# A change to a kernel

A Trainium2 kernel in raw Bass. Each change is traced through the code before it is run; then its result is given, and at the end why.

## The inputs

From the reference program:

~~~python
D_MODEL = 1024
BATCH = 1
SEQ = 256
DEPTH = 2
HEAD_DIM = 64
ROPE_THETA = 10000.0
EPS = 1e-6
F32 = jnp.float32
A_HEADS = 4
MOBA_BLOCK = 256
MOBA_TOPK = 3
MOBA_QCHUNK = 32
B_HEADS = 4
IDX_HEADS = 8
IDX_DIM = 64
DSA_TOPK_MAX = 256
DSA_QCHUNK = 64
C_HEADS = 4
C_VDIM = 2 * HEAD_DIM
DIFF_QCHUNK = 128
N_GROUPS = 4
EXPERTS_PER_GROUP = 8
N_EXPERTS = N_GROUPS * EXPERTS_PER_GROUP
EXPERT_TOPK = 2
D_EXPERT = 512
MOE_BLOCK = 256
A_W = A_HEADS * HEAD_DIM
B_W = B_HEADS * HEAD_DIM
C_QK_W = C_HEADS * HEAD_DIM
C_W = C_HEADS * C_VDIM
IN_SIZES = (A_W, A_W, A_W, B_W, B_W, B_W, IDX_HEADS * IDX_DIM, IDX_DIM, IDX_HEADS,
            C_QK_W, C_QK_W, C_QK_W, C_QK_W, C_W, D_MODEL, D_MODEL, D_MODEL)
D_IN = 3 * A_W + 3 * B_W + IDX_HEADS * IDX_DIM + IDX_DIM + IDX_HEADS + 4 * C_QK_W + C_W + 3 * D_MODEL
kernel_name = 'hybrid_moba_dsa_diffattn_hiermoe'
_drawn_inputs = setup_inputs
def setup_inputs(seed: int = 0) -> dict:
    key = jax.random.key(seed)
    ks = jax.random.split(key, 20)
    def nrm(k, shape, scale):
        return jax.random.normal(k, shape, F32) * scale
    return {
        'x': nrm(ks[0], (BATCH, SEQ, D_MODEL), 1.0),
        'norm_attn': 1.0 + nrm(ks[1], (DEPTH, D_MODEL), 0.02),
        'w_in': nrm(ks[2], (DEPTH, D_MODEL, D_IN), D_MODEL ** -0.5),
        'qk_gain': 1.0 + nrm(ks[3], (DEPTH, 6, HEAD_DIM), 0.02),
        'idx_k_gain': 1.0 + nrm(ks[4], (DEPTH, IDX_DIM), 0.02),
        'diff_lambda': nrm(ks[5], (DEPTH, 4, HEAD_DIM), 0.1),
        'diff_subln_gain': 1.0 + nrm(ks[6], (DEPTH, C_VDIM), 0.02),
        'w_proj_a': nrm(ks[7], (DEPTH, A_W, D_MODEL), A_W ** -0.5),
        'w_proj_b': nrm(ks[8], (DEPTH, B_W, D_MODEL), B_W ** -0.5),
        'w_proj_c': nrm(ks[9], (DEPTH, C_W, D_MODEL), C_W ** -0.5),
        'w_out': nrm(ks[10], (DEPTH, D_MODEL, D_MODEL), D_MODEL ** -0.5),
        'norm_ffn': 1.0 + nrm(ks[11], (DEPTH, D_MODEL), 0.02),
        'w_group': nrm(ks[12], (DEPTH, D_MODEL, N_GROUPS), D_MODEL ** -0.5),
        'b_group': nrm(ks[13], (DEPTH, N_GROUPS), 0.01),
        'w_router': nrm(ks[14], (DEPTH, D_MODEL, N_EXPERTS), D_MODEL ** -0.5),
        'b_router': nrm(ks[15], (DEPTH, N_EXPERTS), 0.01),
        'w_e_gate': nrm(ks[16], (DEPTH, N_EXPERTS, D_MODEL, D_EXPERT), D_MODEL ** -0.5),
        'w_e_up': nrm(ks[17], (DEPTH, N_EXPERTS, D_MODEL, D_EXPERT), D_MODEL ** -0.5),
        'w_e_down': nrm(ks[18], (DEPTH, N_EXPERTS, D_EXPERT, D_MODEL), D_EXPERT ** -0.5),
    }
def setup_inputs(seed=0):
    import zlib
    import numpy as np
    out = dict(_drawn_inputs(seed))
    spreads = {}
    factors = {'b_group': 8.101, 'b_router': 2.94}
    for name, (base, spread) in spreads.items():
        noise = np.random.default_rng([zlib.crc32(name.encode()), seed]).standard_normal(out[name].shape)
        drawn = base * np.exp(spread * noise) if base else spread * noise
        out[name] = jnp.asarray(drawn.astype(out[name].dtype))
    for name, factor in factors.items():
        out[name] = (out[name] * factor).astype(out[name].dtype)
    return out
~~~

## The kernel

This version passes the check below. Parts that the changes do not touch are left out, as marked.

~~~python
from contextlib import ExitStack
import concourse.bass as bass
from concourse import mybir
P = 128
T = 256
NT = T // P
D = 1024
KD = D // P
DEPTH = 2
HD = 64
EPS = 1e-6
SCALE = HD ** -0.5
NHEAD = 4
IDX_HEADS = 8
TOPK = min(256, T // 4)
CV = 2 * HD
# ... lines 17 to 19 left out
FE = 512
KF = FE // P
# ... lines 22 to 28 stand in the diff
QKV = GATES // W
MIX_RING = 4
MIX_SLABS = FULL + 1 + 4
QUARTERS = 4 * MIX_SLABS
QW = KD * W // 4
QBUFS = 4
LEAD = QBUFS - 1
# ... lines 36 to 41 stand in the diff
QA, VA, QB, VB, QI, KI, WI, Q1, K1, VC = 0, 512, 768, 1280, 1536, 2048, 2112, 2120, 2632, 3144
GROUPS = [
# ... lines 44 to 47 left out
    (Q1, 1, 8, 4, 17, 5),
# ... lines 49 to 55 stand in the diff
T_CHUNKS = 13
T_GROUP = [(0, 4), (4, 4), (8, 4), (12, 1), (0, 4), (4, 4)]
MAPS = [("idx", t, T_QI + 2 * g, None) for t in range(NT) for g in range(2)]
# ... lines 59 to 63 left out
UNIT_OF = {}
# ... lines 65 to 67 left out
UNITS = len(UNIT_OF)
V_OF = {"A": VA, "B": VB, "C2": VC}
O_OF = {"A": 0, "B": 256, "C2": 512}
def _order():
    steps = []
    def piece(*chunks):
        steps.extend(("quarter", 4 * s + 2 * half + i) for s, half in chunks for i in range(2))
    def step(*names):
        steps.extend(names)
# ... lines 77 to 80 left out
    piece((3, 0), (3, 1))
    step(("turn", 1))
    piece((4, 0), (4, 1))
# ... lines 84 to 101 stand in the diff
    step(("turn", 5), ("scores", 8))
    piece((10, 0))
    step(("scores", 9))
# ... lines 105 to 115 left out
def trunk(nc, x, norm_attn, w_in, qk_gain, idx_k_gain, diff_lambda, diff_subln_gain, w_proj_a,
          w_proj_b, w_proj_c, w_out, norm_ffn, w_group, b_group, w_router, b_router,
          w_e_gate, w_e_up, w_e_down, c_square, c_rope, c_causal, c_row, c_lam, out):
    F = mybir.dt.float32
    FR = mybir.dt.float32r
# ... lines 121 to 124 left out
    AX = mybir.AxisListType
    ctx = ExitStack()
    with ctx:
        def sb(name, shape, dt=F):
            return ctx.enter_context(nc.sbuf_tensor(name, shape, dt))
        def sem(name):
            return ctx.enter_context(nc.semaphore(name))
        ring = [sb(f"ring{k}", [P, KD * W]) for k in range(MIX_RING)]
        w_hi = nc.alloc_sbuf_tensor_at("w_hi", [P, QBUFS, QW], FR, offset=nc.sbuf_base)
# ... lines 134 to 155 stand in the diff
        causal = sb("causal", [P, NT, T])
        row = sb("row", [P, 72])
        iota64, limits = row[:, 0:64], row[:, 64:67]
        lamc = sb("lamc", [P, DEPTH, 2])
# ... lines 160 to 165 left out
        subln = sb("subln", [P, CV])
        eps = sb("eps", [P, 1])
# ... lines 168 to 170 left out
        hss = sb("hss", [P, NT, NSUM])
        hrt = sb("hrt", [P, NT, NSUM])
        hrs = sb("hrs", [P, NT, NSUM])
        wis = sb("wis", [P, NT, IDX_HEADS])
        m8 = sb("m8", [P, 8])
        mx = sb("mx", [P, 2, NHEAD])
# ... lines 177 to 185 stand in the diff
        lg = sb("lg", [P, NT, NR])
# ... lines 187 to 227 left out
        bank = [ctx.enter_context(nc.psum_tensor(f"bank{b}", [P, 512], F)) for b in range(8)]
# ... lines 229 to 231 left out
        slab_loaded = [sem(f"slab_loaded{k}") for k in range(RING)]
        slab_credit = sem("slab_credit")
# ... lines 234 to 242 left out
        lo_done = sem("lo_done")
        quarter_mm = sem("quarter_mm")
        in_mm = sem("in_mm")
        in_evac = sem("in_evac")
        sums_ready = sem("sums_ready")
        roots_ready = sem("roots_ready")
        rotated = sem("rotated")
        qkT_mm = sem("qkT_mm")
        qkT_act = sem("qkT_act")
        map_mm = sem("map_mm")
        relu_done = sem("relu_done")
# ... lines 254 to 259 left out
        probT_dve = sem("probT_dve")
# ... lines 261 to 266 stand in the diff
        oT_mm = sem("oT_mm")
        oT_hi = sem("oT_hi")
        oT_lo = sem("oT_lo")
        branch_used = sem("branch_used")
        mT_mm = sem("mT_mm")
        mT_hi = sem("mT_hi")
        mT_lo = sem("mT_lo")
# ... lines 274 to 283 left out
        pick_ready = sem("pick_ready")
# ... lines 285 to 308 left out
        def count_of(eng, passes):
            return eng.snap(passes, min_val=0, max_val=4 * DEPTH)
# ... lines 311 to 322 stand in the diff
        @block.sync
        def _(sp):
# ... lines 325 to 331 left out
            with sp.Fori(0, DEPTH) as L:
# ... lines 333 to 347 left out
                w_in_v = w_in[L, :, :].rearrange("(p c) n -> p c n", c=KD)
# ... lines 349 to 355 stand in the diff
                    if n < FULL:
                        sp.dma_start(slab, w_in_v[:, :, W * n:W * n + W]).then_inc(slab_loaded[k], 16)
                    elif n == FULL:
                        sp.dma_start(ring[k][:, 0:KD * TAIL].rearrange("q (c n) -> q c n", c=KD),
                                     w_in_v[:, :, FULL * W:D_IN]).then_inc(slab_loaded[k], 16)
                    elif n < FULL + 3:
                        h = n - FULL - 1
                        for w, a, b in ((w_proj_a, 0, 2), (w_proj_b, 2, 4), (w_proj_c, 4, 8)):
                            sp.dma_start(slab[:, a:b, :],
                                         w[L, :, :].rearrange("(c p) n -> p c n", p=P)[:, :, h * W:h * W + W]).then_inc(slab_loaded[k], 16)
                    else:
# ... lines 367 to 393 stand in the diff
            sp.dma_start(out_view, xres[:, :, :]).then_inc(stored, 16)
            sp.wait_ge(stored, 16)
        @block.tensor
        def _(pe):
# ... lines 398 to 400 left out
            with pe.Fori(0, DEPTH) as L:
# ... lines 402 to 416 left out
                def quarter(n):
# ... lines 418 to 420 left out
                    for t in range(NT):
# ... lines 422 to 425 left out
                        for c in range(2):
                            k = 2 * qc + c
                            mm = parts(bank[t][:, 0:w], n, h_hi[:, k, P * t:P * t + P], h_lo[:, k, P * t:P * t + P],
                                       w * c, w, k == 0, k == KD - 1)
                        if t == 0 and qc == 3:
# ... lines 431 to 438 stand in the diff
                            mm.then_inc(oT_mm, 1)
                turned = [0]
# ... lines 441 to 446 stand in the diff
                            src = ki2[:, t, :] if g == 3 else qkv[:, t, col:col + P]
# ... lines 448 to 456 stand in the diff
                        pe.wait_ge(relu_done, NIDX * L + NIDX)
# ... lines 458 to 502 left out
                def branch_quarter(n):
                    h, qc = (n - BRANCH0) // 4, n % 4
                    r = 3 * h + min(qc, 2)
                    pe.wait_ge(lo_done, QUARTERS * L + n + 1)
# ... lines 507 to 512 stand in the diff
                                       W * c, W, c == 0 and qc < 3, c == 1 and qc != 2)
                    mm.then_inc(quarter_mm, 1)
# ... lines 515 to 521 left out
                def out_quarter(n):
# ... lines 523 to 526 left out
                    for t in range(NT):
                        for h in range(2):
                            mm = parts(bank[4 + 2 * t + h][:, :], n, m_hi[:, t, k, :], m_lo[:, t, k, :], W * h, W, k == 0, k == KD - 1)
                        if t == 0 and k == KD - 1:
# ... lines 531 to 537 stand in the diff
                for n in range(BRANCH0 + 6, OUT0):
                    branch_quarter(n)
                out_quarter(OUT0)
# ... lines 541 to 559 left out
                nc.tensor.matmul(bank[5][:, 2 * NE:3 * NE], ones, chosen[:, 0, :], start=True, stop=False)
# ... lines 561 to 570 stand in the diff
                                                      start=t == 0, stop=t == NT - 1)
                            if c % 4 == 3:
# ... lines 573 to 585 stand in the diff
                            mm = nc.tensor.transpose(bank[6][:, P * t:P * t + P], pickw[:, t, :], ident)
                        mm.then_inc(pickwT_mm, 1)
                        pe.wait_ge(hid_ready, pairs + 1)
                        for c in range(KF):
                            mm = nc.tensor.transpose(bank[4 + c // 2][:, P * (c % 2):P * (c % 2) + P], hid[:, c, :], ident)
# ... lines 591 to 597 stand in the diff
                                pe.wait_ge(pickwT_ready, pairs + 1)
                            for c in range(KF):
                                if h == 0 and c == 2:
# ... lines 601 to 607 stand in the diff
                                        mm.then_inc(slab_credit, 1)
                        for h in range(2):
                            pe.wait_ge((y_act, y_dve)[h], pairs + 1)
                            for t in range(NT):
# ... lines 612 to 617 stand in the diff
            act.sem_inc(in_evac, NT)
            act.wait_ge(consts_in, 96)
            passes = counter(act, "act")
            with act.Fori(0, DEPTH) as L:
                p0 = count_of(act, passes)
                pairs0 = p0 * PAIRS
                def norm(n):
                    for t in range(NT):
                        if n == 1:
                            act.wait_ge(x_mixed, 4 * L + 2 * t + 2)
                        nc.scalar.activation(xs_flat[:, t, :], xres[:, t, :], ACT.Square, accum_out=ssq[:, t:t + 1]).then_inc(squared, 1)
                        act.wait_ge(squared, NT * (NORMS * L + n) + t + 1)
                        nc.scalar.activation(rt[:, t:t + 1], ssq[:, t:t + 1], ACT.Sqrt, bias=eps[:, 0:1], scale=1.0 / D).then_inc(rooted, 1)
                    act.wait_ge(rstd_ready, NORMS * L + n + 1)
                    nc.scalar.activation(xs[:, 0, :, :].rearrange("q c p -> q p c"), xres[:, 0, :].rearrange("q (p c) -> q p c", c=KD),
                                         ACT.Copy, scale=rstd[:, 0:1]).then_inc(xs_act, 1)
                def split_hi(n):
                    wait_mix_slab(act, n // 4, L, pairs0)
                    if n >= QBUFS:
                        act.wait_ge(quarter_mm, QUARTERS * L + n - QBUFS + 1)
# ... lines 638 to 646 stand in the diff
# ... lines 647 to 649 left out
                def chunk_out(s, t):
# ... lines 651 to 655 left out
                    src = bank[t]
                    if (s, t) == (11, 0):
                        wait_apart(act, rotated, NGROUPS * (L + 1))
                    if s < QKV:
                        nc.scalar.activation(qkv[:, t, W * s:W * s + w], src[:, 0:w], ACT.Copy).then_inc(in_evac, 1)
# ... lines 661 to 673 stand in the diff
                def turn(g):
# ... lines 675 to 680 left out
                def scores(m):
# ... lines 682 to 694 left out
                    for h in range(NHEAD):
                        p = sprob[m % 2][h][:, 0:nk]
                        mm = nc.scalar.activation(p, p, ACT.Exp, bias=nb[:, m % 2, h:h + 1],
                                                  scale=SCALE, accum_out=den[:, m % 2, h:h + 1])
                    mm.then_inc(exp_done, 1)
                def values(m):
                    kind, t, _, _ = MAPS[m]
# ... lines 702 to 729 stand in the diff
                act.wait_ge(edif_ready, L + 1)
                nc.scalar.activation(eexp[:, :], edif[:, :], ACT.Exp).then_inc(eexp_ready, 1)
                wait_apart(act, routed, L + 1)
                n_pass = act.value_load(npass[0:1, 0:1], min_val=1, max_val=4)
# ... lines 734 to 740 stand in the diff
                        act.wait_ge(hidT_mm, 2 * pairs + 1)
                        nc.scalar.activation(hidT[:, 0:2, :].rearrange("q c s -> q (c s)"), bank[4][:, 0:2 * P], ACT.Copy).then_inc(hidT_act, 1)
                        act.wait_ge(down_mm, pairs + 1)
# ... lines 744 to 758 left out
        def _(dve):
# ... lines 760 to 767 left out
            dve.sem_inc(x_dve, 1)
            passes = counter(dve, "dve")
            with dve.Fori(0, DEPTH) as L:
                p0 = count_of(dve, passes)
                pairs0 = p0 * PAIRS
                dve.wait_ge(smalls_in, 16 * SMALLS * (L + 1))
                def norm(n, gain):
                    for t in range(NT):
                        dve.wait_ge(rooted, NT * (NORMS * L + n) + t + 1)
                        last = v.reciprocal(rstd[:, t:t + 1], rt[:, t:t + 1])
                    last.then_inc(rstd_ready, 1)
                    dve.drain()
                    v.tensor_scalar(xs[:, 1, :, :].rearrange("q c p -> q p c"), xres[:, 1, :].rearrange("q (p c) -> q p c", c=KD),
                                    rstd[:, 1:2], None, ALU.mult).then_inc(xs_dve, 1)
                    for t in range(NT):
                        for h in range(2):
                            dve.wait_ge(hT_mm, 4 * (NORMS * L + n) + 2 * t + h + 1)
                            src = bank[4 + 2 * t + h][:, :].rearrange("q (c s) -> q c s", c=4)
                            dst = (h_hi, hnT)[n][:, 4 * h:4 * h + 4, P * t:P * t + P]
                            last = v.tensor_tensor(dst, src, gain[:, 4 * h:4 * h + 4].unsqueeze(2).broadcast_to([P, 4, P]), ALU.mult)
                            if n == 0:
                                dve.drain()
                                for c in range(4):
                                    k = 4 * h + c
                                    last = v.scalar_tensor_tensor(out=h_lo[:, k, P * t:P * t + P], in0=src[:, c, :], scalar=gain[:, k:k + 1],
                                                                  in1=h_hi[:, k, P * t:P * t + P].bitcast(F), op0=ALU.mult, op1=ALU.subtract)
                            last.then_inc(hT_ready, 1)
# ... lines 795 to 803 left out
                for n in range(2):
                    v.tensor_tensor_reduce(xs_flat[:, n, 0:HD], dlam[:, 2 * n, :], dlam[:, 2 * n + 1, :], 1.0, 0.0, ALU.mult, ALU.add,
# ... lines 806 to 827 stand in the diff
# ... lines 828 to 843 left out
                    dve.sem_inc(rotated, 1)
                for g in range(4):
# ... lines 846 to 857 stand in the diff
                    dve.wait_ge(relu_done, NIDX * L + m + 1)
                    for h in range(NHEAD):
# ... lines 860 to 867 left out
                def select(t):
                    nk = P * (t + 1)
                    v.tensor_tensor(left[t][:, 0:nk], score[t][:, 0:nk], causal[:, t, 0:nk], ALU.add)
                    dve.drain()
                    for _ in range(TOPK // 8):
                        v.max(m8[:, :], left[t][:, 0:nk])
                        dve.drain()
                        v.match_replace(left[t][:, 0:nk], m8[:, :], left[t][:, 0:nk], TAKEN)
                        dve.drain()
                    v.tensor_scalar(picked[t][:, 0:nk], left[t][:, 0:nk], 2 * NEG, NEG, ALU.is_gt, ALU.mult)
                    dve.drain()
                    v.tensor_tensor(picked[t][:, 0:nk], picked[t][:, 0:nk], causal[:, t, 0:nk], ALU.add)
                    dve.drain()
# ... lines 881 to 899 left out
                def finish(m):
# ... lines 901 to 910 left out
                    sq = pairs_of_heads[m % 2].rearrange("q g (h k) -> q g h k", h=2)[:, :, :, 0:CV]
# ... lines 912 to 930 stand in the diff
                    if kind == "C2":
# ... lines 932 to 946 left out
# ... lines 947 to 969 stand in the diff
                            m = merged[:, t, W * h:W * h + W]
                            last = v.tensor_tensor(m, m, branch[:, t, :], ALU.add)
                    last.then_inc(branch_used, 1)
# ... lines 973 to 981 stand in the diff
                    else:
                        dve.wait_ge(quarter_mm, QUARTERS * (L + 1))
# ... lines 984 to 1060 left out
                with dve.Fori(0, n_pass) as ps:
                    one_hot(0)
                    with dve.Fori(0, PAIRS) as i:
                        pairs = dve.snap((p0 + ps) * PAIRS + i)
                        for h in range(2):
# ... lines 1066 to 1072 stand in the diff
                        dve.wait_ge(hidT_mm, 2 * pairs + 2)
# ... lines 1074 to 1080 stand in the diff
                    dve.drain()
                dve.sem_inc(smalls_free, 1)
# ... lines 1083 to 1110 left out
def kernel(**inputs):
# ... lines 1112 to 1121 left out
    for name, a in arrays.items():
        args.append(nc.dram_tensor(name, a.shape, _mybir.dt.from_np(a.dtype), kind="ExternalInput").ap())
    args.append(nc.dram_tensor("out", (1, T, D), _mybir.dt.float32, kind="ExternalOutput").ap())
# ... lines 1125 to 1127 left out
~~~

## The check

Each version is built for the chip and then run in the instruction-level simulator with its race detector on. The run must end, and the outputs must be finite and agree with the reference within bounds. A version can fail by a data race, a semaphore race, a deadlock, NaN or inf, wrong values, a read of memory that it has not written, or a refusal by the build. The simulator fills memory that was never written with NaN and refuses most reads of bytes that still belong to an earlier tile.

## Change 1, to the kernel above

~~~diff
--- before.py
+++ after.py
@@ -22,7 +22,7 @@
 NR = NG + NE
 D_IN = 6728
 GATES = D_IN - 3 * D
-RING = 6
+RING = 8
 W = 512
 FULL = D_IN // W
 TAIL = D_IN - FULL * W
@@ -36,6 +36,10 @@
 BRANCH0 = 4 * (FULL + 1)
 OUT0 = BRANCH0 + 8
 PAIRS = NE // 2
+PAIR_SLABS = 6
+BODY = 4
+BODIES = PAIRS // BODY
+ROUNDS = BODY * PAIR_SLABS // RING
 SLOTS = 64
 NEG = -1e30
 TAKEN = -3e38
@@ -49,7 +53,7 @@
     (K1, 1, 8, 5, 25, 6),
 ]
 NGROUPS = len(GROUPS)
-NORMED = [g for g, group in enumerate(GROUPS) if group[4] is not None]
+ROOTS = [0, 1, 3, 4]
 NSUM = 33
 NSETS = 8
 T_QA, T_KA, T_QB, T_KB, T_QI, T_KI, T_Q1, T_Q2, T_K1, T_K2 = 0, 2, 4, 6, 8, 12, 0, 2, 4, 6
@@ -84,18 +88,18 @@
     step(("turn", 2), ("roots", 3))
     piece((5, 0))
     step(("turn", 3), ("scores", 0), ("scores", 1), ("scores", 2), ("scores", 3))
-    piece((5, 1), (6, 0))
-    step(("scores", 4))
-    piece((6, 1))
+    piece((5, 1))
+    step(("lambda",), ("scores", 4))
+    piece((6, 0))
     step(("values", 4), ("scores", 5))
-    piece((7, 0))
+    piece((6, 1), (7, 0))
     step(("values", 5), ("scores", 6))
     piece((7, 1))
     step(("values", 6), ("scores", 7))
     piece((8, 0))
-    step(("values", 7), ("roots", 4))
+    step(("values", 7))
     piece((8, 1))
-    step(("roots", 5))
+    step(("roots", 4))
     piece((9, 0))
     step(("turn", 4))
     piece((9, 1))
@@ -134,22 +138,26 @@
         ring.append(sb("ring4", [P, KD * W]))
         w_lo = nc.alloc_sbuf_tensor_at("w_lo", [P, QBUFS, QW], FR, offset=nc.sbuf_base)
         ring.append(sb("ring5", [P, KD * W]))
+        ring.append(nc.alloc_sbuf_tensor_at("ring6", [P, KD * W], F, offset=nc.sbuf_base))
+        h_hi = sb("h_hi", [P, KD, T], FR)
+        h_lo = sb("h_lo", [P, KD, T], FR)
+        SPARE = NT * GATES - KD * W
+        ring.append(nc.alloc_sbuf_tensor_at("ring7", [P, KD * W], F, offset=nc.sbuf_base + 4 * SPARE))
         qkv = sb("qkv", [P, NT, GATES])
         gates = sb("gates", [P, NT, 3 * D])
         xres = sb("xres", [P, NT, D])
         m_lo = nc.alloc_sbuf_tensor_at("m_lo", [P, NT, KD, P], FR, offset=nc.sbuf_base)
         xs = sb("xs", [P, NT, KD, P])
         xs_flat = xs[:, :, :, :].rearrange("q t c p -> q t (c p)")
-        h_hi = sb("h_hi", [P, KD, T], FR)
-        h_lo = sb("h_lo", [P, KD, T], FR)
         m_hi = nc.alloc_sbuf_tensor_at("m_hi", [P, NT, KD, P], FR, offset=nc.sbuf_base)
         qkT = sb("qkT", [P, T_CHUNKS, T])
         gcos = gates[:, :, 2048:2560].rearrange("q t (g d) -> q t g d", g=NSETS)
         gsin = gates[:, :, 2560:3072].rearrange("q t (g d) -> q t g d", g=NSETS)
         gain_b = gates[:, 1, 1600:1600 + 7 * HD].rearrange("q (g d) -> q g d", g=7)
-        merged = qkv[:, :, 0:D]
-        branch = qkv[:, :, D:D + W]
-        hnT = qkv[:, 0, 3 * W:3 * W + KD * T].rearrange("q (c t) -> q c t", c=KD)
+        qkv_flat = qkv[:, :, :].rearrange("q t n -> q (t n)")
+        merged = qkv_flat[:, 0:2 * D].rearrange("q (t n) -> q t n", t=NT)
+        branch = qkv_flat[:, 2 * D:2 * D + 2 * W].rearrange("q (t n) -> q t n", t=NT)
+        hnT = qkv_flat[:, 0:KD * T].rearrange("q (c t) -> q c t", c=KD)
         square = sb("square", [P, 3, P])
         ident, tri, ones = square[:, 0, :], square[:, 1, :], square[:, 2, :]
         rope = sb("rope", [P, 2, NT, HD])
@@ -177,9 +185,9 @@
         nb = sb("nb", [P, 2, NHEAD])
         den = sb("den", [P, 2, NHEAD])
         rden = sb("rden", [P, 2, NHEAD])
-        oss = sb("oss", [P, NHEAD])
-        ort = sb("ort", [P, NHEAD])
-        ors = sb("ors", [P, NHEAD])
+        oss = sb("oss", [P, NT, NHEAD])
+        ort = sb("ort", [P, NT, NHEAD])
+        ors = sb("ors", [P, NT, NHEAD])
         ldot = sb("ldot", [P, 2])
         lexp = sb("lexp", [P, 2])
         nlam = sb("nlam", [P, 1])
@@ -261,6 +269,7 @@
         pv_mm = sem("pv_mm")
         o_ready = sem("o_ready")
         oss_ready = sem("oss_ready")
+        heads_ready = sem("heads_ready")
         ort_ready = sem("ort_ready")
         ldot_ready = sem("ldot_ready")
         lexp_ready = sem("lexp_ready")
@@ -311,12 +320,14 @@
         def wait_apart(eng, signal, value):
             eng.wait_ge(signal, value)
             eng.sem_inc(past_wait, 1)
-        MIX_LOADS = (6, 6, 5, 5, 0, 0)
+        MIX_LOADS = (5, 5, 6, 6, 0, 0, 0, 0)
         def slot_of(n):
-            return (n + 2) % MIX_RING
+            return n % MIX_RING
+        def pair_slab(j, k):
+            return (PAIR_SLABS * j + k) % RING, (PAIR_SLABS * j + k) // RING
         def wait_mix_slab(eng, n, L, pairs0):
             eng.wait_ge(slab_loaded[slot_of(n)],
-                        16 * (MIX_LOADS[slot_of(n)] * L + pairs0 + n // MIX_RING + 1 + (2 if n >= FULL + 1 and slot_of(n) < 2 else 0)))
+                        16 * (MIX_LOADS[slot_of(n)] * L + pairs0 + n // MIX_RING + 1 + (2 if n // 2 == (FULL + 1) // 2 else 0)))
         def score_bank(m):
             return 6 if m in (1, 3) else 2
         block = ctx.enter_context(nc.Block())
@@ -349,7 +360,7 @@
                 for n in range(MIX_SLABS):
                     k = slot_of(n)
                     if n < MIX_RING:
-                        sp.wait_ge(slab_credit, 6 * pairs0 + k + 1)
+                        sp.wait_ge(slab_credit, PAIR_SLABS * pairs0 + k + 1)
                     else:
                         sp.wait_ge(lo_done, QUARTERS * L + 4 * (n - MIX_RING + 1))
                     slab = ring[k][:, :].rearrange("q (c n) -> q c n", c=KD)
@@ -367,27 +378,30 @@
                         h = n - FULL - 3
                         sp.dma_start(ring[k][:, :].rearrange("q (c n) -> q c n", c=4),
                                      w_out[L, D // 2 * h:D // 2 * h + D // 2, :].rearrange("(c p) n -> p c n", p=P)).then_inc(slab_loaded[k], 16)
-                def load_expert(k, i):
+                def load_expert(pair, j, k):
                     w = (w_e_gate, w_e_up, w_e_down)[k // 2]
-                    sp.dma_start(ring[k][:, :], w[L, 2 * i + k % 2, :, :].rearrange("(p c) n -> p (c n)", p=P)).then_inc(slab_loaded[k], 16)
-                def load_pair(pairs, i):
-                    for k in range(RING):
-                        sp.wait_ge(slab_credit, 6 * pairs + k + 1)
-                        load_expert(k, i)
-                for k in range(MIX_RING):
-                    sp.wait_ge(lo_done, QUARTERS * L + 4 * (MIX_SLABS - MIX_RING + k + 1))
-                    load_expert(k, 0)
-                for k in range(MIX_RING, RING):
-                    sp.wait_ge(quarter_mm, QUARTERS * (L + 1))
-                    load_expert(k, 0)
-                with sp.Fori(1, PAIRS) as i:
-                    load_pair(pairs0 + i, i)
+                    slot = pair_slab(j, k)[0]
+                    sp.dma_start(ring[slot][:, :], w[L, 2 * pair + k % 2, :, :].rearrange("(p c) n -> p (c n)", p=P)).then_inc(slab_loaded[slot], 16)
+                def load_body(pairs, b, first=0):
+                    for n in range(first, BODY * PAIR_SLABS):
+                        sp.wait_ge(slab_credit, PAIR_SLABS * (pairs + BODY * b) + n + 1)
+                        load_expert(BODY * b + n // PAIR_SLABS, n // PAIR_SLABS, n % PAIR_SLABS)
+                for slot, signal, value in ((7, oT_mm, 4 * (L + 1)),
+                                            (2, lo_done, QUARTERS * L + OUT0 - 4), (3, lo_done, QUARTERS * L + OUT0),
+                                            (6, quarter_mm, QUARTERS * L + OUT0),
+                                            (0, lo_done, QUARTERS * L + OUT0 + 4), (1, lo_done, QUARTERS * (L + 1)),
+                                            (4, quarter_mm, QUARTERS * (L + 1)), (5, quarter_mm, QUARTERS * (L + 1))):
+                    sp.wait_ge(signal, value)
+                    load_expert(slot // PAIR_SLABS, slot // PAIR_SLABS, slot % PAIR_SLABS)
+                load_body(pairs0, 0, RING)
+                with sp.Fori(1, BODIES) as b:
+                    load_body(pairs0, b)
                 wait_apart(sp, routed, L + 1)
                 n = sp.value_load(npass[0:1, 0:1], min_val=1, max_val=4)
                 with sp.If(n > 1):
                     with sp.Fori(1, n) as more:
-                        with sp.Fori(0, PAIRS) as i:
-                            load_pair(pairs0 + more * PAIRS + i, i)
+                        with sp.Fori(0, BODIES) as b:
+                            load_body(pairs0 + more * PAIRS, b)
                 sp.reg_add(passes, passes, n)
             sp.wait_ge(x_act, DEPTH)
             sp.wait_ge(x_dve, DEPTH + 1)
@@ -431,8 +445,8 @@
                             mm.then_inc(in_mm, 1)
                     mm.then_inc(quarter_mm, 1)
                 def heads():
-                    pe.wait_ge(o_ready, UNITS * (L + 1))
-                    for t in range(NT):
+                    for t in range(NT):
+                        pe.wait_ge(heads_ready, NT * L + t + 1)
                         for h in range(2):
                             for j in range(4):
                                 mm = nc.tensor.transpose(bank[4 + 2 * t + h][:, P * j:P * j + P], xs[:, t, 4 * h + j, :], ident)
@@ -441,6 +455,8 @@
                 def turn(g):
                     pe.wait_ge(rotated, NGROUPS * L + g + 1)
                     k0, nk = T_GROUP[g]
+                    if turned[0]:
+                        pe.wait_ge(qkT_act, (NGROUPS * NT) * L + turned[0])
                     for t in range(NT):
                         for j in range(nk):
                             col = GROUPS[g][0] + P * j
@@ -448,9 +464,9 @@
                             mm = nc.tensor.transpose(bank[4 + t][:, P * j:P * j + P], src, ident)
                         mm.then_inc(qkT_mm, 1)
                     turned[0] += NT
-                    pe.wait_ge(qkT_act, NGROUPS * NT * L + turned[0])
                 def scores(m):
                     kind, t, tq, tk = MAPS[m]
+                    pe.wait_ge(qkT_act, NGROUPS * NT * L + turned[0])
                     if 2 <= m < NIDX:
                         pe.wait_ge(relu_done, NIDX * L + m - 1)
                     elif m == NIDX:
@@ -507,6 +523,8 @@
                     if r >= 2 and qc < 3:
                         pe.wait_ge(branch_used, 6 * L + r - 1)
                     for t in range(NT):
+                        if n == BRANCH0:
+                            pe.wait_ge(oT_lo, 4 * L + 2 * t + 2)
                         for c in range(2):
                             k = 2 * qc + c
                             mm = parts(bank[2 * (r % 2) + t][:, :], n, h_hi[:, k, P * t:P * t + P], h_lo[:, k, P * t:P * t + P],
@@ -531,7 +549,6 @@
                             mm.then_inc(out_mm, 1)
                     mm.then_inc(quarter_mm, 1)
                 pe.wait_ge(in_evac, NT * ((FULL + 1) * (L + 1)) + NT)
-                pe.wait_ge(oT_lo, 4 * (L + 1))
                 for n in range(BRANCH0, BRANCH0 + 6):
                     branch_quarter(n)
                 turn_merged(0)
@@ -561,10 +578,13 @@
                 nc.tensor.matmul(bank[5][:, 2 * NE:3 * NE], ones, chosen[:, 1, :], start=False, stop=True).then_inc(rank_mm, 1)
                 wait_apart(pe, routed, L + 1)
                 n_pass = pe.value_load(npass[0:1, 0:1], min_val=1, max_val=4)
-                with pe.Fori(0, n_pass) as ps:
-                    with pe.Fori(0, PAIRS) as i:
-                        pairs = pe.snap((p0 + ps) * PAIRS + i)
-                        pe.wait_ge(pick_ready, (p0 + ps) * (PAIRS + 1) + i + 1)
+                def pair_steps(ps, b, j, pairs):
+                        def loaded(k):
+                            slot, times = pair_slab(j, k)
+                            pe.wait_ge(slab_loaded[slot], 16 * (MIX_LOADS[slot] * (L + 1) + ROUNDS * (BODIES * (p0 + ps) + b) + times + 1))
+                        def slab(k):
+                            return ring[pair_slab(j, k)[0]]
+                        pe.wait_ge(pick_ready, (p0 + ps) * (PAIRS + 1) + BODY * b + j + 1)
                         for c in range(KD):
                             for t in range(NT):
                                 mm = nc.tensor.matmul(bank[6 + c // 4][:, P * (c % 4):P * (c % 4) + P], xs[:, t, c, :], pick[:, t, :],
@@ -573,13 +593,13 @@
                                 mm.then_inc(gather_mm, 1)
                         for m in range(2):
                             for k in (2 * m, 2 * m + 1):
-                                pe.wait_ge(slab_loaded[k], 16 * (MIX_LOADS[k] * (L + 1) + pairs + 1))
+                                loaded(k)
                             for c in range(KD):
                                 if m == 0 and c % 4 == 0:
                                     pe.wait_ge(xgT_ready, 2 * pairs + c // 4 + 1)
                                 for e in range(2):
                                     mm = nc.tensor.matmul(bank[4 + m][SLOTS * e:SLOTS * e + SLOTS, :], xgT[:, c, SLOTS * e:SLOTS * e + SLOTS],
-                                                          ring[2 * m + e][:, W * c:W * c + W], start=c == 0, stop=c == KD - 1)
+                                                          slab(2 * m + e)[:, W * c:W * c + W], start=c == 0, stop=c == KD - 1)
                                     if c == KD - 1:
                                         mm.then_inc(slab_credit, 1)
                         for t in range(NT):
@@ -591,7 +611,7 @@
                             if c % 2 == 1:
                                 mm.then_inc(hidT_mm, 1)
                         for k in (4, 5):
-                            pe.wait_ge(slab_loaded[k], 16 * (pairs + 1))
+                            loaded(k)
                         pe.wait_ge(hidT_act, pairs + 1)
                         for h in range(2):
                             if h == 1:
@@ -601,7 +621,7 @@
                                     pe.wait_ge(hidT_dve, pairs + 1)
                                 for e in range(2):
                                     mm = nc.tensor.matmul(bank[7 - h][SLOTS * e:SLOTS * e + SLOTS, :], hidT[:, c, SLOTS * e:SLOTS * e + SLOTS],
-                                                          ring[4 + e][:, D * c + W * h:D * c + W * h + W], start=c == 0, stop=c == KF - 1)
+                                                          slab(4 + e)[:, D * c + W * h:D * c + W * h + W], start=c == 0, stop=c == KF - 1)
                                     if c == KF - 1 and h == 0 and e == 1:
                                         mm.then_inc(down_mm, 1)
                                     if c == KF - 1 and h == 1:
@@ -612,6 +632,10 @@
                                 mm = nc.tensor.matmul(bank[2 * t + h][:, :], pickwT[:, t, :], ysb[:, W * h:W * h + W],
                                                       start=False, stop=True, skip_group_check=True)
                         mm.then_inc(combined, 1)
+                with pe.Fori(0, n_pass) as ps:
+                    with pe.Fori(0, BODIES) as b:
+                        for j in range(BODY):
+                            pair_steps(ps, b, j, pe.snap((p0 + ps) * PAIRS + BODY * b + j))
                 pe.reg_add(passes, passes, n_pass)
         @block.scalar
         def _(act):
@@ -638,9 +662,9 @@
                     w = QW if n // 4 != FULL else 2 * TAIL
                     nc.scalar.activation(w_hi[:, n % QBUFS, 0:w], ring[slot_of(n // 4)][:, w * (n % 4):w * (n % 4) + w], ACT.Copy).then_inc(hi_done, 1)
                 act.wait_ge(x_dve, L + 1)
+                norm(0)
                 for n in range(LEAD):
                     split_hi(n)
-                norm(0)
                 def quarter(n):
                     if n + LEAD < QUARTERS:
                         split_hi(n + LEAD)
@@ -661,13 +685,13 @@
                     elif s == QKV:
                         v = GATES - QKV * W
                         nc.scalar.activation(qkv[:, t, W * s:GATES], src[:, 0:v], ACT.Copy)
-                        nc.scalar.activation(gates[:, t, 0:W - v], src[:, v:W], ACT.Sigmoid).then_inc(in_evac, 1)
+                        nc.scalar.activation(gates[:, t, 0:W - v], src[:, v:W], ACT.Tanh, scale=0.5).then_inc(in_evac, 1)
                     else:
-                        nc.scalar.activation(gates[:, t, W * s - GATES:W * s - GATES + w], src[:, 0:w], ACT.Sigmoid).then_inc(in_evac, 1)
+                        nc.scalar.activation(gates[:, t, W * s - GATES:W * s - GATES + w], src[:, 0:w], ACT.Tanh, scale=0.5).then_inc(in_evac, 1)
                 def roots(g):
                     _, sets, per, _, h0, _ = GROUPS[g]
-                    nh = sets * per
-                    act.wait_ge(sums_ready, len(NORMED) * L + NORMED.index(g) + 1)
+                    nh = sets * per if g < 4 else NSUM - h0
+                    act.wait_ge(sums_ready, len(ROOTS) * L + ROOTS.index(g) + 1)
                     nc.scalar.activation(hrt[:, :, h0:h0 + nh], hss[:, :, h0:h0 + nh], ACT.Sqrt,
                                          bias=eps[:, 0:1], scale=1.0 / HD).then_inc(roots_ready, 1)
                 turned = [0]
@@ -702,28 +726,31 @@
                     u = UNIT_OF[m]
                     act.wait_ge(probT_mm, 9 * L + (3 * u) // 2 + 1)
                     nc.scalar.activation(probT[u][:, 0, :, :].rearrange("q h t -> q (h t)"), bank[4][:, :], ACT.Copy).then_inc(probT_act, 1)
-                    if kind == "C2":
-                        act.wait_ge(oss_ready, 2 * L + t + 1)
-                        nc.scalar.activation(ort[:, :], oss[:, :], ACT.Sqrt, bias=eps[:, 0:1], scale=1.0 / CV).then_inc(ort_ready, 1)
+                    if (kind, t) == ("C2", NT - 1):
+                        act.wait_ge(oss_ready, NT * (L + 1))
+                        nc.scalar.activation(ort[:, :, :], oss[:, :, :], ACT.Sqrt, bias=eps[:, 0:1], scale=1.0 / CV).then_inc(ort_ready, 1)
                 def heads():
                     pass
-                act.wait_ge(ldot_ready, L + 1)
-                nc.scalar.activation(lexp[:, :], ldot[:, :], ACT.Exp).then_inc(lexp_ready, 1)
+                def exp_lambda():
+                    act.wait_ge(ldot_ready, L + 1)
+                    nc.scalar.activation(lexp[:, :], ldot[:, :], ACT.Exp).then_inc(lexp_ready, 1)
                 for what, *which in ORDER:
-                    {"quarter": quarter, "roots": roots, "turn": turn, "scores": scores, "values": values, "heads": heads}[what](*which)
-                def out_hi(signal_in, value, dst, src, signal_out):
+                    {"quarter": quarter, "roots": roots, "turn": turn, "scores": scores, "values": values, "lambda": exp_lambda, "heads": heads}[what](*which)
+                def out_hi(signal_in, value, dst, src, scale, signal_out):
                     act.wait_ge(signal_in, value)
-                    nc.scalar.activation(dst, src[:, :].rearrange("q (j s) -> q j s", j=4), ACT.Copy).then_inc(signal_out, 1)
+                    nc.scalar.activation(dst, src[:, :].rearrange("q (j s) -> q j s", j=4), ACT.Copy, scale=scale).then_inc(signal_out, 1)
                 for t in range(NT):
+                    if t == 1:
+                        split_hi(BRANCH0 + LEAD)
                     for h in range(2):
-                        out_hi(oT_mm, 4 * L + 2 * t + h + 1, h_hi[:, 4 * h:4 * h + 4, P * t:P * t + P], bank[4 + 2 * t + h], oT_hi)
+                        out_hi(oT_mm, 4 * L + 2 * t + h + 1, h_hi[:, 4 * h:4 * h + 4, P * t:P * t + P], bank[4 + 2 * t + h], 1.0, oT_hi)
                 for n in range(BRANCH0, QUARTERS):
-                    if n + LEAD < QUARTERS:
+                    if BRANCH0 < n < QUARTERS - LEAD:
                         split_hi(n + LEAD)
                     if n in (BRANCH0 + 5, OUT0 + 1):
                         h = (n - BRANCH0) // 8
                         for t in range(NT):
-                            out_hi(mT_mm, 4 * L + 2 * h + t + 1, m_hi[:, t, 4 * h:4 * h + 4, :], bank[(6, 0)[h] + t], mT_hi)
+                            out_hi(mT_mm, 4 * L + 2 * h + t + 1, m_hi[:, t, 4 * h:4 * h + 4, :], bank[(6, 0)[h] + t], 0.5, mT_hi)
                 norm(1)
                 act.wait_ge(gsub_ready, L + 1)
                 nc.scalar.activation(gexp[:, :, :], gsub[:, :, :], ACT.Exp).then_inc(gexp_ready, 1)
@@ -734,7 +761,7 @@
                 with act.Fori(0, n_pass) as ps:
                     with act.Fori(0, PAIRS) as i:
                         pairs = act.snap((p0 + ps) * PAIRS + i)
-                        act.wait_ge(slab_credit, 6 * (pairs0 + ps * PAIRS + i) + RING + 2)
+                        act.wait_ge(slab_credit, PAIR_SLABS * pairs + RING + 2)
                         nc.scalar.activation(sg, bank[4][:, :], ACT.Silu).then_inc(silu_done, 1)
                         act.wait_ge(pickwT_mm, pairs + 1)
                         nc.scalar.activation(pickwT.rearrange("q t s -> q (t s)"), bank[6][:, 0:T], ACT.Copy).then_inc(pickwT_ready, 1)
@@ -806,22 +833,32 @@
                                            ldot[:, n:n + 1])
                 dve.drain()
                 dve.sem_inc(ldot_ready, 1)
+                def sum_squares(g):
+                    col, sets, per, _, h0, _ = GROUPS[g]
+                    nh = sets * per
+                    w = HD * nh
+                    for t in range(NT):
+                        v.tensor_tensor(xs_flat[:, t, W:W + w], qkv[:, t, col:col + w], qkv[:, t, col:col + w], ALU.mult)
+                    dve.drain()
+                    for t in range(NT):
+                        v.tensor_reduce(hss[:, t, h0:h0 + nh], xs_flat[:, t, W:W + w].rearrange("q (h d) -> q h d", h=nh), AX.X, ALU.add)
+                    dve.drain()
                 def rotate(g):
                     col, sets, per, set0, h0, last = GROUPS[g]
                     nh = sets * per
                     w = HD * nh
                     wait_apart(dve, in_evac, NT * ((FULL + 1) * L + last + 1) + NT)
                     if h0 is not None:
-                        for t in range(NT):
-                            v.tensor_tensor(xs_flat[:, t, W:W + w], qkv[:, t, col:col + w], qkv[:, t, col:col + w], ALU.mult)
-                        dve.drain()
-                        for t in range(NT):
-                            v.tensor_reduce(hss[:, t, h0:h0 + nh], xs_flat[:, t, W:W + w].rearrange("q (h d) -> q h d", h=nh), AX.X, ALU.add)
-                        dve.drain()
-                        dve.sem_inc(sums_ready, 1)
-                        dve.wait_ge(roots_ready, len(NORMED) * L + NORMED.index(g) + 1)
-                        v.reciprocal(hrs[:, :, h0:h0 + nh], hrt[:, :, h0:h0 + nh])
-                        dve.drain()
+                        if g != 5:
+                            sum_squares(g)
+                            if g == 4:
+                                wait_apart(dve, in_evac, NT * ((FULL + 1) * L + GROUPS[5][5] + 1) + NT)
+                                sum_squares(5)
+                            dve.sem_inc(sums_ready, 1)
+                            nr = nh if g < 4 else NSUM - h0
+                            dve.wait_ge(roots_ready, len(ROOTS) * L + ROOTS.index(g) + 1)
+                            v.reciprocal(hrs[:, :, h0:h0 + nr], hrt[:, :, h0:h0 + nr])
+                            dve.drain()
                         for t in range(NT):
                             q = qkv[:, t, col:col + w].rearrange("q (h d) -> q h d", h=nh)
                             v.tensor_tensor(q, q, hrs[:, t, h0:h0 + nh].unsqueeze(2).broadcast_to([P, nh, HD]), ALU.mult)
@@ -846,12 +883,6 @@
                     rotate(g)
                 for t in range(NT):
                     v.tensor_scalar(wis[:, t, :], qkv[:, t, WI:WI + IDX_HEADS], IDX_HEADS ** -0.5, None, ALU.mult)
-                dve.wait_ge(lexp_ready, L + 1)
-                v.tensor_tensor(nlam[:, :], lexp[:, 1:2], lexp[:, 0:1], ALU.subtract)
-                dve.drain()
-                v.tensor_tensor(nlam[:, :], nlam[:, :], lamc[:, bass.ds(L, 1), 0:1].rearrange("q a b -> q (a b)"), ALU.subtract)
-                v.tensor_tensor(subln[:, :], subln[:, :], lamc[:, bass.ds(L, 1), 1:2].rearrange("q a b -> q (a b)").broadcast_to([P, CV]), ALU.mult)
-                dve.drain()
                 for m in range(NIDX):
                     _, t, _, _ = MAPS[m]
                     nk = P * (t + 1)
@@ -912,19 +943,21 @@
                     dst4 = dst.rearrange("q (g h) d -> q g h d", g=2)
                     v.tensor_tensor(sq, dst4, dst4, ALU.mult)
                     dve.drain()
-                    v.tensor_reduce(oss[:, :].rearrange("q (g h) -> q g h", g=2), sq, AX.X, ALU.add).then_inc(oss_ready, 1)
-                    dve.wait_ge(ort_ready, 2 * L + t + 1)
-                    v.reciprocal(ors[:, :], ort[:, :])
-                    dve.drain()
-                    v.tensor_tensor(dst, dst, ors[:, :].unsqueeze(2).broadcast_to([P, NHEAD, CV]), ALU.mult)
-                    dve.drain()
+                    v.tensor_reduce(oss[:, t, :].rearrange("q (g h) -> q g h", g=2), sq, AX.X, ALU.add).then_inc(oss_ready, 1)
                     v.tensor_tensor(dst, dst, subln[:, :].unsqueeze(1).broadcast_to([P, NHEAD, CV]), ALU.mult).then_inc(o_ready, 1)
-                for t in range(NT):
-                    select(t)
+                    if t == NT - 1:
+                        dve.wait_ge(ort_ready, L + 1)
+                        v.reciprocal(ors[:, :, :], ort[:, :, :])
+                        dve.drain()
+                        for t2 in range(NT):
+                            dst = xs_flat[:, t2, 512:1024].rearrange("q (h d) -> q h d", h=NHEAD)
+                            v.tensor_tensor(dst, dst, ors[:, t2, :].unsqueeze(2).broadcast_to([P, NHEAD, CV]), ALU.mult).then_inc(heads_ready, 1)
                 mask(NIDX)
                 for m in range(NIDX, len(MAPS)):
                     kind, t, _, _ = MAPS[m]
                     nk = P * (t + 1)
+                    if kind == "A":
+                        select(t)
                     dve.wait_ge(exp_done, SOFT * L + m - NIDX + 1)
                     v.reciprocal(rden[:, m % 2, :], den[:, m % 2, :])
                     dve.drain()
@@ -947,23 +980,30 @@
                     if m + 1 < len(MAPS):
                         dve.drain()
                         if MAPS[m + 1][0] == "C1" and MAPS[m][0] == "B":
+                            dve.wait_ge(lexp_ready, L + 1)
+                            v.tensor_tensor(nlam[:, :], lexp[:, 1:2], lexp[:, 0:1], ALU.subtract)
+                            dve.drain()
+                            v.tensor_tensor(nlam[:, :], nlam[:, :], lamc[:, bass.ds(L, 1), 0:1].rearrange("q a b -> q (a b)"), ALU.subtract)
+                            v.tensor_tensor(subln[:, :], subln[:, :], lamc[:, bass.ds(L, 1), 1:2].rearrange("q a b -> q (a b)").broadcast_to([P, CV]), ALU.mult)
+                            dve.drain()
                             rotate(4)
                             rotate(5)
                         mask(m + 1)
-                def out_lo(signal_in, value, dst, hi, src, signal_out):
+                def out_lo(signal_in, value, dst, hi, src, scale, signal_out):
                     dve.wait_ge(signal_in, value)
-                    v.tensor_tensor(dst, src[:, :].rearrange("q (j s) -> q j s", j=4), hi.bitcast(F), ALU.subtract).then_inc(signal_out, 1)
+                    v.scalar_tensor_tensor(out=dst, in0=src[:, :].rearrange("q (j s) -> q j s", j=4), scalar=scale, in1=hi.bitcast(F),
+                                           op0=ALU.mult, op1=ALU.subtract).then_inc(signal_out, 1)
                 for t in range(NT):
                     for h in range(2):
                         out_lo(oT_hi, 4 * L + 2 * t + h + 1, h_lo[:, 4 * h:4 * h + 4, P * t:P * t + P],
-                               h_hi[:, 4 * h:4 * h + 4, P * t:P * t + P], bank[4 + 2 * t + h], oT_lo)
+                               h_hi[:, 4 * h:4 * h + 4, P * t:P * t + P], bank[4 + 2 * t + h], 1.0, oT_lo)
                 for r in range(6):
                     h, b = r // 3, r % 3
                     dve.wait_ge(quarter_mm, QUARTERS * L + BRANCH0 + 4 * h + (1, 2, 4)[b])
                     for t in range(NT):
                         gate = gates[:, t, D * b + W * h:D * b + W * h + W]
-                        last = v.tensor_tensor(merged[:, t, W * h:W * h + W] if b == 0 else branch[:, t, :],
-                                               bank[2 * (r % 2) + t][:, :], gate, ALU.mult)
+                        last = v.scalar_tensor_tensor(out=merged[:, t, W * h:W * h + W] if b == 0 else branch[:, t, :],
+                                                      in0=gate, scalar=1.0, in1=bank[2 * (r % 2) + t][:, :], op0=ALU.add, op1=ALU.mult)
                     if b > 0:
                         dve.drain()
                         for t in range(NT):
@@ -973,9 +1013,9 @@
                     dve.drain()
                     if r == 3:
                         for t in range(NT):
-                            out_lo(mT_hi, 4 * L + t + 1, m_lo[:, t, 0:4, :], m_hi[:, t, 0:4, :], bank[6 + t], mT_lo)
+                            out_lo(mT_hi, 4 * L + t + 1, m_lo[:, t, 0:4, :], m_hi[:, t, 0:4, :], bank[6 + t], 0.5, mT_lo)
                 for t in range(NT):
-                    out_lo(mT_hi, 4 * L + 2 + t + 1, m_lo[:, t, 4:8, :], m_hi[:, t, 4:8, :], bank[t], mT_lo)
+                    out_lo(mT_hi, 4 * L + 2 + t + 1, m_lo[:, t, 4:8, :], m_hi[:, t, 4:8, :], bank[t], 0.5, mT_lo)
                 for t in range(NT):
                     if t == 0:
                         dve.wait_ge(out_mm, L + 1)
@@ -1066,7 +1106,7 @@
                             dve.wait_ge(gather_mm, 2 * pairs + h + 1)
                             v.tensor_tensor(xgT[:, 4 * h:4 * h + 4, :], bank[6 + h][:, :].rearrange("q (c s) -> q c s", c=4),
                                             g_ffn[:, 4 * h:4 * h + 4].unsqueeze(2).broadcast_to([P, 4, P]), ALU.mult).then_inc(xgT_ready, 1)
-                        dve.wait_ge(slab_credit, 6 * (pairs0 + ps * PAIRS + i) + RING + 4)
+                        dve.wait_ge(slab_credit, PAIR_SLABS * pairs + RING + 4)
                         dve.wait_ge(silu_done, pairs + 1)
                         v.tensor_tensor(hid.rearrange("q c p -> q p c"), sg.rearrange("q (p c) -> q p c", c=KF),
                                         bank[5][:, :].rearrange("q (p c) -> q p c", c=KF), ALU.mult).then_inc(hid_ready, 1)
@@ -1074,7 +1114,7 @@
                         v.tensor_copy(hidT[:, 2:4, :].rearrange("q c s -> q (c s)"), bank[5][:, 0:2 * P]).then_inc(hidT_dve, 1)
                         dve.wait_ge(pickwT_mm, pairs + 1)
                         one_hot(2 * i + 2)
-                        dve.wait_ge(slab_credit, 6 * (pairs0 + ps * PAIRS + i) + RING + 6)
+                        dve.wait_ge(slab_credit, PAIR_SLABS * pairs + RING + 6)
                         v.tensor_copy(ysb[:, W:D], bank[6][:, :]).then_inc(y_dve, 1)
                     dve.drain()
                     v.tensor_scalar(rank[:, :, 0:NE], rank[:, :, 0:NE], float(SLOTS), None, ALU.subtract)
~~~

### Trace

1. Hunks in order.
- RING 6 to 8; new PAIR_SLABS=6, BODY=4, BODIES=PAIRS//BODY, ROUNDS=BODY*PAIR_SLABS//RING.
- NORMED becomes ROOTS (4 entries), and the ORDER steps move.
- ring6 is laid over h_hi/h_lo and ring7 over the tail of qkv; merged, branch and hnT become flat views of qkv.
- oss/ort/ors gain an NT axis, and semaphore heads_ready is new.
- MIX_LOADS, slot_of, pair_slab and wait_mix_slab change.
- SP: load_expert and load_body, with eight first loads.
- PE: heads, turn, scores, the oT_lo wait, pair_steps.
- ACT: norm before split_hi, Tanh gates, roots, exp_lambda, out_hi scale, credit waits.
- DVE: sum_squares, rotate, nlam moved, finish, select moved, out_lo, gate product, credit waits.

2. Constants. NE=32, so PAIRS=16, BODIES=4, ROUNDS=4*6//8=3. FULL=13, MIX_SLABS=18, QUARTERS=72, BRANCH0=56, OUT0=64. One pass loads 16*6=96 expert slabs; over 8 slots that is 12 per slot. Under the old ring of 6 it was 16 per slot, equal to PAIRS.

3. Overlays. GATES=3656, so qkv holds 7312 floats and SPARE=7312-4096=3216. ring7 covers floats 3216..7311. merged ends at 2048, branch at 3072, hnT at 2048, so none meets ring7. ring6 is 4096 floats, exactly h_hi plus h_lo at 2048 each. Neither overlay adds space.

4. Is ring7 filled while qkv is still read? Its load follows `oT_mm, 4 * (L + 1)`. The transposes behind that count come after `pe.wait_ge(heads_ready, NT * L + t + 1)` and after PE's value matmuls, and the Trainium skill's tensor engine page says matmuls complete in program order. DVE has rotated everything before heads_ready. Of the printed readers, none is later.

5. Is ring6 filled early? It waits quarter_mm >= 72L+64, so quarters 0..63 are complete, including all branch quarters that read h_hi/h_lo. Closed.

6. Slots 0..5. Slab 14 is in slot 2 and its quarters 56..59 finish at lo_done 60=OUT0-4. Slab 15 is in slot 3, at 64. Slab 16 is in slot 0, at 68; slab 17 in slot 1, at 72. Slots 4 and 5 overlay the split weights and wait for quarter_mm 72(L+1). All match.

7. Credits. The seeding line is left out; the old waits fit a seed of RING. For n=8 in body 0 the wait is `PAIR_SLABS * (pairs + BODY * b) + n + 1` = 9, meaning seed 8 plus the first consumed slab, slot 0, which pair_slab(1,2)=(0,1) refills. For b=1, n=0 it is 25: slab 16, slot 0, consumed. ACT's RING+2 and DVE's RING+4 and RING+6 fit gate, up and down. At layer 1 after one pass, the first mix load waits 97 and the total is 104. Closed.

8. Loaded counts inside layer 0. slot_of(n)=n%4. Slot 0 gets slabs 0,4,8,12,16, which is 5. Slot 2 gets 2,6,10 plus three DMAs for slab 14, which is 6. MIX_LOADS (5,5,6,6) is right. The extra 2 applies for n//2==7, slabs 14 and 15: slab 14 waits 16*(3+1+2)=96, correct. Slab 16 waits 16*5=80, correct. In pair_steps the first pair waits slot 0 at 16*(5+0+0+1)=96. Last body b=3, j=3, k=5: 23 gives slot 7, times 2, so 16*(0+9+2+1)=192=16*12. Correct.

9. Is the count still right in layer 1? wait_mix_slab reads
`16 * (MIX_LOADS[slot_of(n)] * L + pairs0 + n // MIX_RING + 1 + ...)`.
The term pairs0 stands for earlier expert loads per slot. ACT's printed line is `pairs0 = p0 * PAIRS`, and split_hi passes that to `wait_mix_slab(act, n // 4, L, pairs0)`. With p0=1 after layer 0 (npass at least 1), pairs0=16. By steps 2 and 8 the slot received only 12 expert loads. pair_steps uses the right measure, `ROUNDS * (BODIES * (p0 + ps) + b)`, 12 per pass; wait_mix_slab kept 16.

10. Values at L=1, n=0. ACT waits slab_loaded[0] >= 16*(5+16+0+1)=352. SP has done 5 mix, 12 expert and 1 new mix load: 18*16=288. Can SP go further? Slab 4 into slot 0 needs `sp.wait_ge(lo_done, QUARTERS * L + 4 * (n - MIX_RING + 1))` = 76, which requires layer 1's quarters 0..3 split. The low part needs the high part, and split_hi(0) on ACT is the blocked instruction. SP stops at slab 4 with slot 0 at 288. No other printed increment of slab_loaded exists. With p0 = 2, 3 or 4 the deficit grows from 4 loads to 8, 12 or 16, so no data value frees it.

11. Could norm(0), now before split_hi, alter this? It only runs first and touches no slab semaphore; ACT still arrives at the same wait.

12. Remaining places in layer 0. finish: sq is drained before the reduce, the subln product commutes with ors, and the last t waits ort_ready L+1, drains, then emits heads_ready twice. ACT's oss_ready wait NT*(L+1)=2 is met by both reduces, which DVE issues before waiting on ort_ready. Tanh gates: sigmoid = 0.5*(tanh(x/2)+1), formed by op0 add 1.0, op1 mult, with 0.5 in out_hi and out_lo; only one tensor input there is in PSUM, as required. PE scores now waits qkT_act itself, and turn waits it before rewriting banks 4/5. lexp_ready is waited for only before C1 mapping, while ("lambda",) stands before scores 4 in ACT's order. No earlier stop appears.

13. Weighing. The riskiest new memory accesses, ring6 and ring7, are covered by quarter_mm and oT_mm. The miscounted slab_loaded target at the start of layer 1 is certain on every schedule: a request for 352 against a ceiling of 288. The forecast is that the run gets through layer 0 and then hangs, with ACT, SP, DVE and PE waiting on each other.

Verdict before the run: it deadlocks (chance of passing: 3 in 100).

### Result

The version failed with a data race.

~~~text
RaceCondition: Single-core race (core 0)
READ(wis) without proper synchronization with prior op WRITE(wis) which is DVE instruction #97, but this READ is only synchronized with DVE instructions through #96.
Prior Instruction I-4232 : DVE TensorScalarPtr out=[dt.float32@wis_set:[[16, 128], [1, 8]]] in=[dt.float32@qkv_set+2112:[[7312, 128], [1, 8]], 0.3535533905932738] op0=AluOpType.mult reverse0=False op1=AluOpType.bypass reverse1=False apply_transpose=False is_tensor_scalar_addr=False is_scalar_tensor_tensor=False is_tensor_tensor_scan=False negate_second_output=False 
Current Instruction I-4235 : DVE TensorScalarPtr wait:S[relu_done]>=R[DVE_tmp_4115] out=[dt.float32@qkv_set+1536:[[7312, 128], [1, 128]]] in=[dt.float32@qkv_set:[[7312, 128], [1, 128]], dt.float32@wis_set:[[16, 128], [1, 1]]] op0=AluOpType.mult reverse0=False op1=AluOpType.bypass reverse1=False apply_transpose=False is_tensor_scalar_addr=False is_scalar_tensor_tensor=False is_tensor_tensor_scan=False negate_second_output=False 
  Fi
~~~

## Trying a fix

The message sets DVE write #97 of `wis`, the t=1 pass of the product from `qkv` column 2112, against a DVE read covered only through #96. That reader waits for `relu_done` and takes `wis` as its scalar: the first index-map product, in left-out lines. The message is cut at "Fi". Moving the `nlam` block set this off: its two drains stood between the `wis` loop and `for m in range(NIDX):`, and `relu_done` orders ACT's work, not #97. One drain after the loop covers both t. The moved block and `finish` keep the drains they need. The run stopped before layer 1, where step 10's count stands: the slot receives 12 expert loads per pass, while `pairs0` counts 16, so `wait_mix_slab` needs 12 * `pairs0` in semaphore units.

~~~diff
--- before.py
+++ after.py
@@ -328,5 +328,6 @@
         def wait_mix_slab(eng, n, L, pairs0):
             eng.wait_ge(slab_loaded[slot_of(n)],
-                        16 * (MIX_LOADS[slot_of(n)] * L + pairs0 + n // MIX_RING + 1 + (2 if n // 2 == (FULL + 1) // 2 else 0)))
+                        16 * (MIX_LOADS[slot_of(n)] * L + n // MIX_RING + 1 + (2 if n // 2 == (FULL + 1) // 2 else 0))
+                        + 16 * ROUNDS // BODY * pairs0)
         def score_bank(m):
             return 6 if m in (1, 3) else 2
@@ -884,4 +885,5 @@
                 for t in range(NT):
                     v.tensor_scalar(wis[:, t, :], qkv[:, t, WI:WI + IDX_HEADS], IDX_HEADS ** -0.5, None, ALU.mult)
+                dve.drain()
                 for m in range(NIDX):
                     _, t, _, _ = MAPS[m]
~~~

The drain finishes both `wis` writes before any index map reads them. With one pass done, the layer 1 target for slot 0 becomes 16*(5+0+1)+12*16=288, exactly what SP supplies. Neither edit adds memory or a semaphore. The risk is a further race behind the first one, in the left-out bodies around the moved `select`, the delayed `qkT_act` wait or the new overlays. The printed orders show none, so a pass is likelier than not. Chance of passing: 77 in 100.

The patched version passed the check.

The pass, not run on a chip, confirms the two edits together; neither ran alone. One correction: "the t=1 pass" is false. The write shown reads `qkv_set+2112`, the t=0 address; t=1 would start at 3656+2112=5768. The patch cures the race with one drain, and corrects the slab target without undoing any part of the change. The printed code shows no other place to mend.

## Why change 1 failed

The Trainium skill's VectorE page gives the deciding rule: program order on DVE does not make a read-after-write safe. Before the change, the drains of the moved block protected these lines.

The second fault has its own rule: a wait's target must count the increments that its semaphore really receives. One pass raises a slot by `BODIES * ROUNDS` loads, 12, not by `PAIRS`.

For a chip the race is unclear. The page measured stale per-partition scalars between consecutive instructions, and says one intervening DVE op removed that. Here the t=1 write of `wis` stands between, by the code's order.

The trace in hindsight. Step 1 recorded "nlam moved" and step 12 checked only the block's new place against `("lambda",)`. No step listed what left the old place with it. Step 12's "No earlier stop appears" was therefore false. The removed hunk lines, read next to the `wis` write above them, would have shown a loop that begins with only a `relu_done` wait.

The arithmetic of steps 9 and 10 holds in the code: 352 asked of slot 0 against 288 reached. That hang is a real second fault by the count, though no run reached it, since it needs layer 1 and the race stands already in layer 0. The patched version asks for 288 there, and its run ended. Step 13's forecast that the run gets through layer 0, and its verdict of a deadlock, were false: the race in layer 0 was missed.

To carry over. When a block is moved within an engine's stream in raw Bass, list the drains and waits it carried and check each write before its old place against each read or write of the same bytes after it, per-partition scalar operands included. A wait on another engine's semaphore covers only the writes that engine's signal was ordered after.
